# A change to a kernel

A Trainium2 kernel in raw Bass. Each change is traced through the code before it is run; then its result is given, and at the end why.

## The inputs

From the reference program:

~~~python
D_MODEL = 1024
BATCH = 1
SEQ = 256
DEPTH = 2
EPS = 1e-6
M_HEADS = 4
M_DH = D_MODEL // 8
M_W = M_HEADS * M_DH
M_CHUNK = 128
CONV_K = 4
B_HEADS = 8
B_DH = D_MODEL // 16
B_W = B_HEADS * B_DH
MOBA_BLOCK = 256
MOBA_TOPK = 3
MOBA_QCHUNK = 64
C_HEADS = 8
C_DH = D_MODEL // 16
C_VDH = 2 * C_DH
C_W = C_HEADS * C_VDH
C_QBLOCK = 128
PEER_HEADS = 8
PEER_NKEYS = 128
PEER_N = PEER_NKEYS * PEER_NKEYS
PEER_DK = 256
PEER_TOPK = 16
PEER_TOK_CHUNK = 128
IN_EVEN = 4 * M_W + 2 * M_HEADS + 3 * B_W
MIX_EVEN = M_W + B_W
IN_ODD = 4 * C_HEADS * C_DH + C_HEADS * C_VDH
N_EVEN = (DEPTH + 1) // 2
N_ODD = DEPTH // 2
DEPTH_2 = 1
HEAD_DIM = 64
MEM_LEN = 256
GRID_W = 64
NA_HEADS = D_MODEL // (2 * HEAD_DIM)
NA_WIN_ROWS = 8
NA_WIN_COLS = 16
DIL_PAIRS = ((128, 1), (512, 4), (2048, 16))
DIL_GROUPS = len(DIL_PAIRS)
DIL_HEADS_PER_GROUP = D_MODEL // (4 * HEAD_DIM)
DIL_HEADS = DIL_GROUPS * DIL_HEADS_PER_GROUP
DIL_BLOCK = 128
MEM_HEADS = 4
T5_BUCKETS = 32
T5_MAX_DIST = 1024
def setup_inputs(seed=0):
    out = dict(first_inputs(seed))
    for name, value in second_inputs(seed + 1).items():
        if name != "x":
            out[name + "_2"] = value
    return out
def setup_inputs(seed=0):
    import zlib
    import numpy as np
    out = dict(_drawn_inputs(seed))
    spreads = {}
    factors = {'norm_mix_g': 2.987,
     'ev_igate_b': 8.0,
     'ev_mnorm_g': 2.896,
     'ev_qn_g': 3.937,
     'ev_kn_g': 5.23,
     'od_qn_g': 4.071,
     'od_kn_g': 3.066,
     'g_mix_2': 2.908,
     'qk_gain_2': 3.791,
     't5_table_2': 3.173,
     'g_mem_2': 8.0,
     'b_r1_2': 50.44,
     'b_r2_2': 27.112,
     'od_onorm_g': 3.363,
     'na_rpb_2': 5.596,
     'g_ffn_2': 8.0}
    for name, (base, spread) in spreads.items():
        noise = np.random.default_rng([zlib.crc32(name.encode()), seed]).standard_normal(out[name].shape)
        drawn = base * np.exp(spread * noise) if base else spread * noise
        out[name] = jnp.asarray(drawn.astype(out[name].dtype))
    for name, factor in factors.items():
        out[name] = (out[name] * factor).astype(out[name].dtype)
    return out
~~~

## The kernel

This version passes the check below. Parts that the changes do not touch are left out, as marked.

~~~python
import math
from contextlib import ExitStack
import numpy as np
import concourse.bass as bass
from concourse import mybir
F32 = mybir.dt.float32
U32 = mybir.dt.uint32
ALU = mybir.AluOpType
ACT = mybir.ActivationFunctionType
AX = mybir.AxisListType
P = 128
HALF = P // 2
D = 1024
S = 256
T = S // P
KT = D // P
EPS = 1e-6
NEG = -1e30
RING = 4
CH = 512
M_HEADS, M_DH = 4, 128
B_HEADS, C_HEADS, NA_HEADS, MEM_HEADS = 8, 8, 8, 4
DIL_GROUPS, DIL_HPG = 3, 4
DIL_PAIRS = ((128, 1), (512, 4), (2048, 16))
GRID_W, NA_KR, NA_KC = 64, 15, 31
T5_BUCKETS, T5_MAX_DIST = 32, 1024
LAM_INIT = 0.8 - 0.6 * math.exp(-0.3)
PEER_H, NKEYS, TOPK = 8, 128, 16
PEER_N = NKEYS * NKEYS
SLOTS = PEER_H * TOPK
UNITS = T * PEER_H
PICKS = 2 * UNITS * TOPK
ROWS = 8
DIAGS = 8
# ... lines 35 to 43 stand in the diff
QUADS = N_EXP // QUAD
CAP = P // QUAD
FULL = CAP
PIECES = 12
C_ID, C_DIST, C_MASKT, C_NAM, C_BLK, C_IOTA = 0, 128, 512, 768, 832, 960
C_SEL = C_IOTA + P
C_N = C_SEL + 1
C_COND, C_GAIN, C_MIX1, C_CONV, C_GATE, C_GATEB, C_ROUTE = (C_N + o for o in (0, 8, 18, 26, 58, 122, 124))
C_ALL = C_ROUTE + 288
VECS = 20
MIX_VECS = (12, 13, 14, 15)
MIX_ORDER = ((0, 0), (1, 0), (0, 1), (1, 1), (2, 0), (3, 0), (2, 1), (3, 1))
VEC_PARTS = ((0, 0), (0, 2), (2, 3), (3, 5), (5, 6), (6, 8), (8, 10), (10, 12))
G_EVQ, G_EVK, G_ODQ, G_ODK, G_NAQ, G_NAK, G_DLQ, G_DLK, G_MMQ, G_MMK = range(10)
TW = 2 * S - 1
RW = 2 * GRID_W - 1
NDR = 7
def slope(h):
    return 2.0 ** (-8.0 * (h + 1) / 8)
def shape_constants():
    c = np.zeros((P, C_N), np.float32)
    p = np.arange(P)[:, None]
    c[:, C_ID:C_ID + P] = np.eye(P)
    dist = p + P - np.arange(3 * P)[None]
    c[:, C_DIST:C_DIST + 3 * P] = np.where(dist >= 0, dist, -NEG)
    c[:, C_MASKT:C_MASKT + S] = np.where(p <= np.arange(S)[None], 0, NEG)
    qc = p % GRID_W
    first = np.clip(qc - 8, 0, GRID_W - 16)
    kc = np.arange(GRID_W)[None]
    c[:, C_NAM:C_NAM + GRID_W] = np.where((kc >= first) & (kc < first + 16), 0, NEG)
    c[:, C_BLK:C_BLK + P] = (p // 64) == (np.arange(P)[None] // 64)
    c[:, C_IOTA:C_IOTA + P] = np.arange(P)[None]
    c[:, C_SEL:C_SEL + 1] = p % 32 == 0
    rel = np.arange(TW) - (S - 1)
    nb = T5_BUCKETS // 2
    exact = nb // 2
    n = np.abs(rel)
    nf = np.maximum(n, 1).astype(np.float32)
    large = exact + (np.log(nf / np.float32(exact)) / np.float32(math.log(T5_MAX_DIST / exact))
                     * np.float32(nb - exact)).astype(np.int32)
    bucket = (rel > 0) * nb + np.where(n < exact, n, np.minimum(large, nb - 1))
    onehot = np.zeros((T5_BUCKETS, TW), np.float32)
    onehot[bucket, np.arange(TW)] = 1
    dmask = np.zeros((DIL_HPG, DIL_GROUPS, TW), np.float32)
    for g, (win, dil) in enumerate(DIL_PAIRS):
        dmask[:, g] = np.where((rel % dil == 0) & (n <= win // 2), 0, NEG)
    return c, onehot, dmask
def weight_stream():
# ... lines 92 to 94 left out
    for n in (2, 3, 0, 1):
        slots.append(("ada", view("ada_w", 0, n * CH), [("part", n), ("quarters", n)]))
    vecs = [("vec", view("ada_w", l, n * CH), [("sum" if l == 0 or n >= 10 else "row", l, n)])
# ... lines 98 to 104 left out
    def vec(n):
# ... lines 106 to 108 left out
    vec(1)
    cols("in0", w, 0, 0)
    vec(1)
    cols("in0", w, 512, 4)
    vec(1)
    rows("in0", w, 1024, ("zn", 0))
    vec(1)
    rows("in0", w, 1536, ("zn", 512))
    vec(2)
    cols("in0", w, 2056, 8)
    vec(2)
    cols("in0", w, 2568, 12)
    vec(2)
    rows("in0", w, 3080, ("zn", 1024))
    vec(6)
    rows("out0", ("ev_w_out", 0), 0, ("y", 0))
    rows("out0", ("ev_w_out", 0), CH, ("y", CH))
    vec(4)
# ... lines 127 to 142 left out
def attention_segments(stage, v):
# ... lines 144 to 147 left out
    def unit(chunk, base, parts):
        u = len(units)
        units.append(dict(chunk=chunk, base=base, n=len(parts), first=len(segs)))
        for i, (qt, kt, b, bias, val) in enumerate(parts):
            segs.append(dict(u=u, i=i, q=qt[b:b + 64, :], k=kt[b:b + 64, :], bias=bias, v=val, first=i == 0,
                             last=i == len(parts) - 1, keys=(P, S) if bias[0] == "alibi" else (S, S)))
# ... lines 154 to 160 left out
def last_segments(v):
# ... lines 162 to 164 left out
    def seg(u, qt, kt, h, bias, val, home, free, low, first=True, last=True):
        b = 64 * (h % 2)
        segs.append(dict(u=u, base=64 * (u % 2), q=zt(qt + h // 2)[b:b + 64, :], k=zt(kt + h // 2)[b:b + 64, :], bias=bias, v=val,
                         home=home, free=free, low=low, first=first, last=last))
# ... lines 169 to 186 left out
def program(nc, a, out):
    ctx = ExitStack()
    with ctx:
# ... lines 190 to 239 left out
        rowbuf = [arena[:, 2048 * b:2048 * (b + 1)] for b in ROW_HOMES]
        ring1 = [mod[:, 0:2048], tk[:, 4096:6144]]
        ring2 = [work[:, :], ring1[1]]
        wq_home = [ring1[0], ring1[1], rowbuf[ROW_HOMES.index(2)], rowbuf[ROW_HOMES.index(3)], rowbuf[ROW_HOMES.index(4)],
# ... lines 244 to 264 left out
        gp = ctx.enter_context(nc.psum_tensor("gp", [P, 2, 512], F32))
# ... lines 266 to 276 left out
        gemm_done = sem("gemm_done")
        gemm_moved = sem("gemm_moved")
# ... lines 279 to 340 left out
        ada_spread = sem("ada_spread")
        ada_moved = sem("ada_moved")
# ... lines 343 to 368 left out
        a_y = sem("a_y")
        d_ysq = sem("d_ysq")
        d_yroot = sem("d_yroot")
        d_y = sem("d_y")
        lam_s = sem("lam_s")
        lam_e = sem("lam_e")
        lam_in = sem("lam_in")
        t5_in = sem("t5_in")
        t5_mm = sem("t5_mm")
        t5_sum = sem("t5_sum")
        bias_w = sem("bias_w")
        acc_done = sem("acc_done")
        bias_in = sem("bias_in")
        r_in = sem("r_in")
        r_mm = sem("r_mm")
        r_pre = sem("r_pre")
        r_exp = sem("r_exp")
        r_done = sem("r_done")
        p_in = [sem(f"p_in{i}") for i in range(AHEAD)]
        p_used = sem("p_used")
        e_up = sem("e_up")
        e_act = sem("e_act")
        e_sig = sem("e_sig")
        e_down = sem("e_down")
        e_acc = sem("e_acc")
        out_done = sem("out_done")
        rank_done = sem("rank_done")
        over_ready = sem("over_ready")
        over_sum = sem("over_sum")
        flag_ready = sem("flag_ready")
        sel_ready = sem("sel_ready")
        gath_done = sem("gath_done")
        selt_done = sem("selt_done")
        selt_moved = sem("selt_moved")
        xe_moved = sem("xe_moved")
        up_silu = sem("up_silu")
        up_act = sem("up_act")
        hid_turned = sem("hid_turned")
        hid_moved = sem("hid_moved")
        down_moved = sem("down_moved")
        scat_done = sem("scat_done")
        scat_read = sem("scat_read")
        slots = weight_stream()
        phase_slots = {}
        for n, (name, _, _) in enumerate(slots):
# ... lines 414 to 420 stand in the diff
            order = turns_of[kind]
            r = order[taken.get(kind, 0) % len(order)]
            taken[kind] = taken.get(kind, 0) + 1
            place.append(r)
            before.append(max((k for k in range(n) if place[k] == r), default=None))
            use.append(held[r])
            held[r] += 1
        in_order = list(phase_slots["ada"])
        for m, n in enumerate(phase_slots["in0"]):
            in_order += [n] + vec_slots[slice(*VEC_PARTS[m])]
        in_order += vec_slots[10:12]
        order = [(n, j) for n in in_order for j in range(len(slots[n][2]))]
# ... lines 433 to 440 stand in the diff
        group_of = {grp: g for g, grp in enumerate(order)}
        last_group = {}
        for (n, _), g in group_of.items():
            last_group[n if n == "query" else slots[n][0]] = g + 1
        g_n = len(order)
        def group_end(n):
            return group_of[n, len(slots[n][2]) - 1] + 1
        def blocks_weighed(i):
            return i + 1 - sum(k < i for k in MIX_VECS)
        def slot_free(engine, n):
            if n in mix_slots:
                engine.wait_ge(gemm_done, group_of[n, 0] + 1)
            elif n in vec_slots:
                engine.wait_ge(acc_done, blocks_weighed(vec_slots.index(n)))
            else:
                engine.wait_ge(gemm_done, group_end(n))
        def rows_left(r):
            return PICKS - ROWS + max(ROW_HOMES.index(2 * r), ROW_HOMES.index(2 * r + 1)) + 1
        NLOADS = 3
        THIRD = 3 * SLOTS
        def landed(n):
            return 16 * (n // ROWS + 1)
        def norm_count(n):
            return {0: 1, 2: 2}[n]
        def q_of(t, p):
            return WQ1 + PARTS * t + p
        def scores_of(l, t, head):
            return PEER_H * (2 * l + t) + (SECOND_ORDER.index(head) if (l, t) == (0, 1) else head)
        def ring_landed(q):
            return 16 * (q // 2 - 1)
        flat_y = y_g2[:, 0:T * D]
        stat = tk[:, 5888:6144]
        zero = tk[:, 5632:5632 + S]
        views = dict(zt=zt, zn=zn, memv=memv, dist=dist, dil_bias=dil_bias, na_bias=na_bias, flat_y=flat_y, flat_h=flat_h, work=work,
                     spare=mod[:, 2048:5120], stat=stat, zero=zero)
        att = {"moba": attention_segments("moba", views)}
        causal = att["moba"][1]
        causal_home = [work[:, CH * j:CH * (j + 1)] for j in range(4)] + [tk[:, CH * j:CH * (j + 1)] for j in range(3)] + [work[:, 0:CH]]
        last_segs, wide = last_segments(views)
        B0, U0 = len(att["moba"][1]), len(att["moba"][0])
        turned_last = [tk[:, 4608:5120], tk[:, 5120:5632], work[:, 2 * CH:3 * CH], work[:, 3 * CH:4 * CH]]
        den_last = stat[:, 64:96]
        CONVS = 6
        weighed_w = [zbuf[:, 4096 + CH * (i - 18):4096 + CH * (i - 17)] if i >= 18 else flat_h[:, CH * ((i + (i >= 16) * 2) % 4):CH * ((i + (i >= 16) * 2) % 4 + 1)]
# ... lines 485 to 576 left out
        earlier = gvec[:, P:2 * P]
# ... lines 578 to 610 left out
        def _(sync):
# ... lines 612 to 620 left out
            for n in range(vec_slots[18]):
# ... lines 622 to 633 left out
            for n in range(vec_slots[18], phase_slots["in2"][0]):
# ... lines 635 to 638 left out
            slot_free(sync, vec_slots[18])
# ... lines 640 to 644 left out
            sync.wait_ge(d_mm, SECOND_ORDER.index(5) + 1)
# ... lines 646 to 716 left out
        def _(pool):
# ... lines 718 to 778 left out
            for n in range(PICKS):
# ... lines 780 to 790 left out
                elif ROW_HOMES[b] in (2, 3, 4):
                    pool.wait_ge(gemm_done, group_of["query", ROW_HOMES[b]] + 1)
                else:
                    r = ROW_HOMES[b] // 2
# ... lines 795 to 810 left out
        def _(pe):
            def project(name, part=slice(None), tile=None):
                for n in phase_slots[name][part]:
                    _, _, groups = slots[n]
                    w = ring[:, place[n], :].rearrange("p (k c) -> p k c", k=KT)
                    if name not in ("vec", "mix") or tile == 0:
                        pe.wait_ge(w_landed[place[n]], 16 * (use[n] + 1))
                    for j, grp in enumerate(groups):
# ... lines 819 to 841 left out
                        elif grp[0] in ("sum", "row"):
                            i = vec_slots.index(n)
# ... lines 844 to 959 left out
            def last_values(p):
                for i in (2 * p, 2 * p + 1):
# ... lines 962 to 966 left out
                    for c in range(T):
                        rows, c0 = sg["v"]
                        mm = pe.matmul(op[sg["base"]:sg["base"] + 64, q % 2, 0:S], rows[:, c, c0:c0 + 64],
                                       turned_last[i % 4][:, c * S:(c + 1) * S],
                                       start=sg["first"] and c == 0, stop=sg["last"] and c == T - 1, skip_group_check=True)
                    mm.then_inc(o_done, 1)
            def last_projection():
                steps = [((), ()), ((0, 1), ()), ((2, 3), ()), ((4, 5), ()), ((6, 7), (0, 1)), ((8, 9), (2, 3))]
                for m, (sums, spreads) in enumerate(steps):
                    project("in2", slice(m, m + 1))
# ... lines 977 to 1053 left out
            def out0_tile0(m, k0, k1):
                n = phase_slots["out0"][m]
# ... lines 1056 to 1088 left out
            def mix(i):
                if i < len(MIX_ORDER):
                    k, j = MIX_ORDER[i]
                    project("mix", slice(k, k + 1), tile=j)
# ... lines 1093 to 1154 left out
            def first_query(head):
                g = group_of["query", head]
                w = wq_home[head].rearrange("p (k c) -> p k c", k=KT)
                pe.wait_ge(query_in(head), 16 if head < 2 or head == 4 else 32 if head < 4 else 48)
                pe.wait_ge(gemm_moved, g - 1)
                for c in range(2):
                    for k in range(KT):
                        mm = pe.matmul(gp[:, g % 2, c * P:(c + 1) * P], w[:, k, c * P:(c + 1) * P], hT[:, k, 0:P], start=k == 0, stop=k == KT - 1)
                mm.then_inc(gemm_done, 1)
            def second_query(head):
                q = SECOND_ORDER.index(head)
# ... lines 1166 to 1176 left out
            def score_part(l, t, head):
                n = scores_of(l, t, head)
                if (l, t) == (0, 0):
                    pe.wait_ge(gemm_moved, group_of["query", head] + 1)
                elif l == 0:
                    pe.wait_ge(d_moved, n % PEER_H + 1)
                else:
                    pe.wait_ge(d_moved, q_of(t, IN1 + OUT1 + head) + 1)
                if n >= 2:
                    pe.wait_ge(sub_moved, n - 1)
                for c in range(2):
                    mm = pe.matmul(sp_[:, n % 2, c * P:(c + 1) * P], zt1[:, n % 2, c, :], keysT[:, c, :], start=True, stop=True)
                mm.then_inc(sub_done, 1)
            summed = [0]
            def sum_row(n):
                if n % SLOTS == 0 and n:
                    pe.wait_ge(sum_read, n // SLOTS)
                pe.wait_ge(diag_ready, n + 1)
                for b in range(2):
                    for i in range(0, P, HALF):
                        o = (i + b * HALF) % P
                        mm = pe.matmul(op[o:o + HALF, b, :], diag[i:i + HALF, n % DIAGS, i:i + HALF],
                                       rowbuf[n % ROWS][i:i + HALF, D + b * 512:D + (b + 1) * 512],
                                       start=n % SLOTS == 0, stop=n % SLOTS == SLOTS - 1, skip_group_check=True)
                mm.then_inc(vsum, 1)
            def rows_to(n):
                while summed[0] < n:
                    sum_row(summed[0])
                    summed[0] += 1
            def spread_ada(i):
                m = 4 + i
                r = 32 * (m % 4)
                if i >= 2:
                    pe.wait_ge(ada_moved, i - 1)
                pe.matmul(gp[:, i % 2, :], quarter[r:r + 1, :].to_broadcast([1, P]), ada_rows[r:r + 1, m // 4, :],
                          start=True, stop=True).then_inc(ada_spread, 1)
            def spread_columns():
                pe.wait_ge(ada_moved, 6)
                for m in range(4):
                    r = 32 * m
                    bank = (gp, tp)[m // 2][:, m % 2, :]
                    for c in range(4):
                        mm = pe.matmul(bank[:, c:c + 1], ada_rows[r:r + 1, 0, c * P:(c + 1) * P], quarter[r:r + 1, :],
                                       start=True, stop=True)
                mm.then_inc(modc_mm, 1)
# ... lines 1222 to 1231 stand in the diff
                    if s >= 24 and (s - 24) % 4 == 0 and (s - 24) // 4 < 6:
                        spread_ada((s - 24) // 4)
                    if s == 50:
                        spread_columns()
                    if s == 84:
                        hT_ready()
                        pe.wait_ge(modc_moved, 1)
                    if 84 <= s < 84 + 2 * WQ1 and s % 2 == 0:
                        second_query(SECOND_ORDER[(s - 84) // 2])
                    if 87 <= s < 87 + 2 * WQ1 and s % 2 == 1:
                        score_part(0, 1, SECOND_ORDER[(s - 87) // 2])
            def turn_tile(src, t):
                for b in range(2):
                    for c in range(4):
                        k = 4 * b + c
                        mm = pe.transpose(tp[:, b, c * P:(c + 1) * P], src[:, t, k * P:(k + 1) * P], ident)
                    mm.then_inc(d_turned, 1)
            def part(t, p):
                q = q_of(t, p)
                w = ring1[q % 2].rearrange("p (k c) -> p k c", k=KT)
                bank = gp[:, q % 2, 0:S]
                tok = slice(P, S) if t else slice(0, P)
                pe.wait_ge(w1_in[q % 2], ring_landed(q))
                pe.wait_ge(d_moved, q - 1)
                if 8 <= p < 16:
                    for k in range(KT):
                        mm = pe.matmul(bank, hT[:, k, tok], w[:, k, :], start=k == 0, stop=k == KT - 1)
                else:
                    for c in range(2):
                        for k in range(KT):
                            mm = pe.matmul(bank[:, c * P:(c + 1) * P], w[:, k, c * P:(c + 1) * P], hT[:, k, tok],
                                           start=k == 0, stop=k == KT - 1)
                mm.then_inc(d_mm, 1)
            def sum_squares(t, j):
                pe.wait_ge(d_sq, 4 * t + j + 1)
                pe.matmul(sp_[32 * j:32 * (j + 1), 0, :], blk[:, 48:80], squares[j % 2], start=True, stop=True).then_inc(d_sqsum, 1)
            def spread_roots(t, j):
                pe.wait_ge(d_sqinv, t + 1)
                if j >= 2:
                    pe.wait_ge(d_qk, 4 * t + j - 1)
                for half in range(2):
                    r = 32 * j + 16 * half
                    mm = pe.matmul(tp[64 * half:64 * (half + 1), j % 2, :], ident[:, r:r + 1].to_broadcast([P, 64]), root64,
                                   start=True, stop=True)
# ... lines 1276 to 1306 left out
            def second_layer(t):
                base = SLOTS * (t + 1)
                for s in range(1, 103):
# ... lines 1310 to 1345 left out
                    if 87 <= s < 87 + 2 * WQ1 and s % 2 == 1:
                        score_part(1, t, (s - 87) // 2)
# ... lines 1348 to 1384 left out
                        rows_to(THIRD + 32 + 4 * j + 2 * half)
                        hT_ready()
                        memory_part(j, half)
                rows_to(THIRD + 41)
                pe.wait_ge(h_ready, 3 * T + 1)
                turn_rows(h[:, 0, :])
                for i in range(len(IN2_PARTS)):
                    rows_to(THIRD + 46 + 5 * i)
                    hT_ready()
                    tile0_part(i)
            pe.wait_ge(loaded, 16 * NLOADS)
            pe.wait_ge(c_ready, 1)
            project("ada")
            keep_clock("ada", 1)
            turn_first()
            hT_ready()
            for m in range(7):
                project("in0", slice(m, m + 1))
                if m == 0:
                    pe.wait_ge(t5_in, 16 * (NA_HEADS + 3))
                    for g in range(DIL_GROUPS):
                        mm = pe.matmul((tp if g < 2 else op)[0:DIL_HPG, g % 2, 0:TW], t5_tab[:, g * DIL_HPG:(g + 1) * DIL_HPG], t5_hot,
                                       start=True, stop=True)
                    mm.then_inc(t5_mm, 1)
                    gates()
                if m == 1:
                    gate_columns()
                project("vec", slice(*VEC_PARTS[m]))
            for i in range(len(QK["moba"])):
                head_sum("moba", i)
            project("vec", slice(10, 12))
            mlstm()
            causal_attention()
            pe.wait_ge(o_read, 3)
            out0_tile0(0, 4, 7)
            pe.wait_ge(o_read, 4)
            out0_tile0(0, 7, 8)
            out0_tile0(1, 4, 8)
            turn_keys(0)
            project("out0", slice(0, 1), tile=1)
            pe.wait_ge(h_ready, T + 1)
            turn_rows(h[:, 0, :])
            hT_ready()
            first_query(0)
            project("vec", slice(12, 14))
# ... lines 1430 to 1443 stand in the diff
            second_layer(0)
            second_layer(1)
            memory_rows()
            rows_to(PICKS)
            pe.wait_ge(d_moved, q_of(T, 2 + len(IN2_PARTS)))
            keep_clock("query", 6)
            turn_normed(1, 3 * T + 1)
            hT_ready()
            last_projection()
            last_attention()
            pe.wait_ge(o_read, 12)
            project("out2", tile=0)
            project("out2", slice(0, 1), tile=1)
            turn_normed(0, 4 * T + 1)
            project("out2", slice(1, 2), tile=1)
            hT_ready()
            route_tile(0)
            turn_normed(1, 5 * T + 1)
            hT_ready()
            route_tile(1).then_inc(r_mm, 1)
            keep_clock("out2", 4)
            def expert(s0, i):
                e2 = s0 // 3
                loop = [piece_landed(QUADS - 1, PIECES - 4 + r if r < 4 else r + 2) for r in range(MOE_RING)]
                for j in range(2):
                    pe.wait_ge(p_in[s0 + j], i * 16 + (loop[s0 + j] + 16))
                    w = moe_slot[s0 + j].rearrange("p (k c) -> p k c", k=KT)
                    for b in range(2):
                        if not (isinstance(i, int) and e2 == 0):
                            pe.wait_ge(e_act, i * 4 + (2 * e2 + b - 1))
                        bank = (sp_ if j == 0 else gp)[:, b, :]
                        for c in range(2):
                            f = 2 * b + c
                            for k in range(KT):
                                mm = pe.matmul(bank[:, c * S:(c + 1) * S], w[:, k, f * P:(f + 1) * P], hT[:, k, :],
                                               start=k == 0, stop=k == KT - 1)
                        mm.then_inc(e_up, 1)
                pe.wait_ge(p_in[s0 + 2], i * 16 + (loop[s0 + 2] + 16))
                w = moe_slot[s0 + 2].rearrange("p (k c) -> p k c", k=4)
                pe.wait_ge(e_act, i * 4 + (2 * e2 + 2))
                for t in range(T):
                    for n in range(2):
                        if not (isinstance(i, int) and e2 == 0):
                            pe.wait_ge(e_acc, i * 8 + (4 * e2 + 2 * t + n - 3))
                        bank = (tp if t == 0 else op)[:, n, :]
# ... lines 1489 to 1510 left out
            def up(p):
# ... lines 1512 to 1516 left out
                for j in range(2):
                    for kk in range(4):
# ... lines 1519 to 1524 left out
                        for k in range(2):
                            for e in range(QUAD):
                                c = slice(e * CAP, (e + 1) * CAP)
# ... lines 1528 to 1557 left out
            def down(p):
# ... lines 1559 to 1561 left out
                for b in range(4):
# ... lines 1563 to 1565 left out
                    for f in range(4):
                        for e in range(QUAD):
                            c = slice(e * CAP, (e + 1) * CAP)
# ... lines 1569 to 1589 left out
            last = QUADS - 1
            up(last)
            scatter(last - 1)
            turn_sel(last, True)
            turn_hidden(last)
            down(last)
# ... lines 1596 to 1604 left out
        def _(act):
# ... lines 1606 to 1610 left out
            def move(name, part=slice(None), tile=None):
                for n in phase_slots[name][part]:
                    for i, grp in enumerate(slots[n][2]):
                        if tile is not None and i != tile:
                            continue
                        g = group_of[n, i]
                        act.wait_ge(gemm_done, g + 1)
                        bank = gp[:, g % 2, :]
                        if grp[0] == "part":
                            dst = (mix_part if name == "mix" else ada_part)[grp[1] % 2]
                        elif grp[0] == "quarters":
                            dst = mod[:, grp[1] * CH:(grp[1] + 1) * CH]
                        elif grp[0] == "sum":
                            _, l, m = grp
                            dst = mod[:, m * CH:(m + 1) * CH] if m < 10 else g2[:, l, (m - 10) * CH:(m - 9) * CH]
                        elif grp[0] in ("row", "fold"):
                            r = 32 * (grp[2] % 4)
                            dst, bank = ada_rows[r:r + 1, grp[2] // 4, :], bank[r:r + 1, :]
                        elif grp[0] == "cols":
                            dst = zt2(grp[2])
                        elif grp[0] == "tile1":
                            dst = chunks(grp[3], grp[2])[:, :, P:S]
                            bank = bank[:, 0:grp[2] * P].rearrange("p (c n) -> p c n", c=grp[2])
                        elif grp[0] == "rows1":
                            dst, bank = zn[:, 1, grp[2]:grp[2] + S], bank[:, 0:S]
                        else:
                            buf, c0 = grp[2]
                            dst = (zn if buf == "zn" else y)[:, grp[1], c0:c0 + CH]
                        act.activation(dst, bank, ACT.Copy).then_inc(gemm_moved, 1)
# ... lines 1640 to 1666 left out
            def last_projection():
                for m in range(6):
                    move("in2", slice(m, m + 1))
# ... lines 1670 to 1676 left out
                move("in2", slice(6, 7))
# ... lines 1678 to 1680 left out
                move("in2", slice(7, 8))
# ... lines 1682 to 1760 left out
            def mix(i):
                if i < len(MIX_ORDER):
                    k, j = MIX_ORDER[i]
                    move("mix", slice(k, k + 1), tile=j)
# ... lines 1765 to 1775 left out
                act.activation(mo_sig, zn[:, :, 512:1024], ACT.Sigmoid).then_inc(sig_done, 1)
            def move_keys(l):
                act.wait_ge(keys_t, l + 1)
                act.activation(keysT, sp_[:, 1, 0:S].rearrange("p (c n) -> p c n", c=2), ACT.Copy).then_inc(keys_m, 1)
            def move_scores(l, t, head):
                n = scores_of(l, t, head)
                act.wait_ge(sub_done, n + 1)
                if l + t:
                    act.wait_ge(idx_ready, PEER_H * (2 * l + t - 1) + head + 1)
                act.activation(sub[:, head, :, :], sp_[:, n % 2, 0:S].rearrange("p (c n) -> p c n", c=2), ACT.Copy).then_inc(sub_moved, 1)
            def move_query(t, q):
                if t == 0:
                    g = group_of["query", q]
                    act.wait_ge(gemm_done, g + 1)
                else:
                    g = q
                    act.wait_ge(d_mm, q + 1)
                act.activation(zt1[:, q % 2, :, :], gp[:, g % 2, 0:S].rearrange("p (c n) -> p c n", c=2),
                               ACT.Copy).then_inc(d_moved if t else gemm_moved, 1)
            def exp_scores(u):
                act.wait_ge(top_ready, u + 1)
                part = gate[:, col(TOPK * u):col(TOPK * u) + TOPK]
                act.activation(part, part, ACT.Exp).then_inc(gate_e, 1)
            weighed = [0]
            def weigh_row(n):
                c = col(n)
                act.wait_ge(udot, n + 1)
                link(act.activation(gelu[:, c:c + 1], dots[:, c:c + 1], ACT.Gelu))
                if n % TOPK == 0:
                    act.wait_ge(gate_ready, n // TOPK + 1)
                link(act.activation(coef[:, c:c + 1], gelu[:, c:c + 1], ACT.Copy, scale=gate[:, c:c + 1]))
                if n >= DIAGS:
                    act.wait_ge(vsum, n - DIAGS + 1)
                act.activation(diag[:, n % DIAGS, :], ident, ACT.Copy, scale=coef[:, c:c + 1]).then_inc(diag_ready, 1)
                phase, row = divmod(n, SLOTS)
                u = EXP_ROWS[min(phase, 1)].get(row)
                if u is not None:
                    exp_scores(PEER_H * phase + u)
            def rows_to(n):
                while weighed[0] < n:
                    weigh_row(weighed[0])
                    weighed[0] += 1
            def tile_root(n):
                act.wait_ge(d_sumsq, n + 1)
                act.activation(small[:, 21:22], small[:, 20:21], ACT.Sqrt).then_inc(d_root, 1)
# ... lines 1821 to 1830 stand in the diff
                        move_turned_rows(1)
                    if s >= 26 and (s - 26) % 4 == 0 and (s - 26) // 4 < 6:
                        i = (s - 26) // 4
                        act.wait_ge(ada_spread, i + 1)
                        act.activation(mod[:, (4 + i) * CH:(5 + i) * CH], gp[:, i % 2, :], ACT.Copy).then_inc(ada_moved, 1)
                    if s == 51:
                        act.wait_ge(modc_mm, 1)
                        for m in range(4):
                            ins = act.activation(modc[:, 4 * m:4 * m + 4], (gp, tp)[m // 2][:, m % 2, 0:4], ACT.Copy)
                        ins.then_inc(modc_moved, 1)
                    if 85 <= s < 85 + 2 * WQ1 and s % 2 == 1:
                        move_query(1, (s - 85) // 2)
                    if 88 <= s < 88 + 2 * WQ1 and s % 2 == 0:
                        move_scores(0, 1, SECOND_ORDER[(s - 88) // 2])
                    if s in (98, 106, 114, 122):
                        exp_scores(PEER_H + (s - 98) // 8)
            def move_turned_tile(t, first, shifted):
                for b in range(2):
                    act.wait_ge(d_turned, first + b + 1)
                    dst = hT[:, 4 * b:4 * b + 4, t * P:(t + 1) * P]
                    if not shifted:
                        act.activation(dst, tp[:, b, :].rearrange("p (c n) -> p c n", c=4), ACT.Copy).then_inc(d_hT, 1)
                        continue
                    act.wait_ge(modc_ready, 1)
                    for c in range(4):
                        k = 4 * b + c
                        ins = act.activation(dst[:, c, :], tp[:, b, c * P:(c + 1) * P], ACT.Identity,
                                             scale=modc[:, KT + k:KT + k + 1], bias=modc[:, k:k + 1])
                    ins.then_inc(d_hT, 1)
            def move_part(t, p):
                q = q_of(t, p)
                tok = slice(t * P, (t + 1) * P)
                src = gp[:, q % 2, 0:S]
                pair = src.rearrange("p (c n) -> p c n", c=2)
                act.wait_ge(d_mm, q + 1)
                if p < 4:
                    ins = act.activation(zq[:, 2 * p:2 * p + 2, :], pair, ACT.Copy)
                elif p < 8:
                    ins = act.activation(zk[:, 2 * (p - 4):2 * (p - 4) + 2, tok], pair, ACT.Copy)
                elif p < IN1:
                    ins = act.activation(zv[:, t, S * (p - 8):S * (p - 7)], src, ACT.Copy)
                elif p < IN1 + OUT1:
                    ins = act.activation(y[:, t, S * (p - IN1):S * (p - IN1 + 1)], src, ACT.Copy)
                else:
                    ins = act.activation(zt1[:, p % 2, :, :], pair, ACT.Copy)
# ... lines 1876 to 1897 left out
            def second_layer(t):
                base = SLOTS * (t + 1)
                for s in range(2, 126):
# ... lines 1901 to 1933 left out
                    if 88 <= s < 88 + 2 * WQ1 and s % 2 == 0:
                        move_scores(1, t, (s - 88) // 2)
# ... lines 1936 to 1956 left out
                rows_to(THIRD + 41)
                act.wait_ge(d_mm, q_of(T, 2))
                act.activation(memv, gp[:, 1, :].rearrange("p (t n) -> p t n", t=T), ACT.Copy).then_inc(d_moved, 1)
                rows_to(THIRD + 43)
                move_turned_rows(0)
                for i, (_, kind, z) in enumerate(IN2_PARTS):
                    rows_to(THIRD + 47 + 5 * i)
                    q = q_of(T, 2 + i)
                    act.wait_ge(d_mm, q + 1)
                    src = gp[:, q % 2, 0:S]
                    if kind == "rows":
                        ins = act.activation(zn[:, 0, z:z + S], src, ACT.Copy)
                    else:
                        ins = act.activation(chunks(z, 2)[:, :, 0:P], src.rearrange("p (c n) -> p c n", c=2), ACT.Copy)
                    ins.then_inc(d_moved, 1)
            act.wait_ge(loaded, 16 * NLOADS)
            act.activation(cact, cact, ACT.Silu).then_inc(c_ready, 1)
            norm(0)
            move("ada")
            move_turned()
            for m in range(7):
                move("in0", slice(m, m + 1))
                if m == 0:
                    gates_in()
                    gates_rest()
                    gates_out()
                if m == 1:
                    move_gates()
                move("vec", slice(*VEC_PARTS[m]))
                if m in (1, 2):
                    for c in range(4 * m - 4, 4 * m):
                        silu(c)
            head_norms("moba")
            move("vec", slice(10, 12))
            mlstm()
            causal_attention()
            move("out0", tile=0)
            move_keys(0)
            tile_root(0)
            move("out0", slice(0, 1), tile=1)
            move_turned_rows(0)
            move_query(0, 0)
            move("vec", slice(12, 14))
            move_scores(0, 0, 0)
# ... lines 2001 to 2015 stand in the diff
            second_layer(0)
            second_layer(1)
            memory_rows()
            rows_to(PICKS)
            half_square(1, 0, x_ready, 4 * T)
            half_square(1, 1, x_ready, 4 * T + 1)
            half_root(2 + 2 * T + 1)
            move_turned_rows(1)
            last_projection()
            last_attention()
            out2_group = [[group_of[n, t] + 1 for n in phase_slots["out2"]] for t in range(T)]
            half_square(0, 0, gemm_moved, out2_group[0][0])
            half_square(0, 1, gemm_moved, out2_group[0][1])
            half_root(4 + 2 * T)
            half_square(1, 0, gemm_moved, out2_group[1][0])
            move_turned_rows(0)
            half_square(1, 1, gemm_moved, out2_group[1][1])
            half_root(4 + 2 * T + 1)
            move_turned_rows(1)
            act.wait_ge(r_pre, 1)
            act.activation(route[:, 128:138], route[:, 128:138], ACT.Exp).then_inc(r_exp, 1)
            def expert(e2, i):
                for b in range(2):
                    act.wait_ge(e_up, i * 8 + (4 * e2 + b + 1))
                    if not (isinstance(i, int) and e2 == 0):
                        act.wait_ge(e_act, i * 4 + (2 * e2 + b - 1))
                    act.activation(uT[:, 2 * b:2 * b + 2, :], sp_[:, b, :].rearrange("p (c n) -> p c n", c=2),
                                   ACT.Silu).then_inc(e_sig, 1)
            def move_first_pair():
                act.wait_ge(gath_done, 1)
                act.activation(xe[:, 0:4, :], op[:, 0, :].rearrange("p (k n) -> p k n", n=P), ACT.Copy).then_inc(xe_moved, 1)
                act.wait_ge(gath_done, 2)
                act.activation(xe[:, 4:8, :], op[:, 1, :].rearrange("p (k n) -> p k n", n=P), ACT.Copy).then_inc(xe_moved, 1)
            def move_pair(p):
                act.wait_ge(gath_done, p + 2)
                act.activation(xe, op[:, :, :].rearrange("p b (k n) -> p (b k) n", n=P), ACT.Copy).then_inc(xe_moved, 1)
            def silu(p):
                act.wait_ge(p_used, p * PIECES + 8)
                act.activation(hid_rows, gp[:, 0, :], ACT.Silu).then_inc(up_silu, 1)
            def move_hidden(p):
                act.wait_ge(hid_turned, p + 1)
                act.activation(hid, gp[:, 0, :].rearrange("p (f n) -> p f n", f=4), ACT.Copy).then_inc(hid_moved, 1)
            def move_sel(p):
                for t in range(T):
# ... lines 2060 to 2080 left out
            last = QUADS - 1
            silu(last)
            move_sel(last)
            move_hidden(last)
# ... lines 2085 to 2092 left out
        def _(v):
# ... lines 2094 to 2098 left out
            def input_norm():
# ... lines 2100 to 2110 left out
                for half in range(2):
                    c = slice(half * CH, (half + 1) * CH)
                    v.wait_ge(gemm_moved, group_end(phase_slots["ada"][half]))
# ... lines 2114 to 2117 left out
                for half in range(2):
                    c = slice(half * CH, (half + 1) * CH)
                    v.wait_ge(gemm_moved, group_end(phase_slots["ada"][2 + half]))
# ... lines 2121 to 2249 left out
            def weigh(i, k0=0, k1=KT):
                n = vec_slots[i]
# ... lines 2252 to 2254 left out
                if 4 <= i < 12:
                    v.wait_ge(gemm_done, group_end(vec_slots[i - 4]))
# ... lines 2257 to 2310 left out
            def mlstm():
                v.wait_ge(gates_c, 1)
                v.wait_ge(bias_w, 48)
                v.wait_ge(gemm_done, group_end(vec_slots[11]))
# ... lines 2315 to 2373 left out
            def first_residual(t):
                v.wait_ge(gemm_moved, group_of[phase_slots["out0"][-1], t] + 1)
# ... lines 2376 to 2388 left out
            def pick_round(rows, best, where, r):
                part = slice(8 * r, 8 * r + 8)
# ... lines 2391 to 2475 left out
            def first_layer_rows():
                for s in range(2, 125):
                    rows_to(s)
                    if s == 12:
                        v.wait_ge(gemm_done, group_end(vec_slots[VECS - 1]))
# ... lines 2481 to 2572 left out
            def last_residual(t, b):
                g = group_of[phase_slots["out2"][b], t]
                c = slice(b * CH, (b + 1) * CH)
# ... lines 2576 to 2581 left out
            def last_norm(t):
# ... lines 2583 to 2586 left out
                for b in range(2):
                    c = slice(b * CH, (b + 1) * CH)
# ... lines 2589 to 2599 left out
            def last_retrieved():
# ... lines 2601 to 2603 left out
                for b in range(2):
                    c = slice(b * CH, (b + 1) * CH)
# ... lines 2606 to 2776 left out
            def select(p):
                for e2 in range(QUAD):
                    for t in range(T):
                        def at(q):
                            return q[:, t, p * QUAD + e2:p * QUAD + e2 + 1] if isinstance(p, int) else q[:, t, bass.ds(p * QUAD + e2, 1)]
                        c = slice(e2 * CAP, (e2 + 1) * CAP)
# ... lines 2783 to 2812 left out
            last = QUADS - 1
            take_up(last)
            add_pair(last - 1)
# ... lines 2816 to 2892 left out
~~~

## The check

Each version is built for the chip and then run in the instruction-level simulator with its race detector on. The run must end, and the outputs must be finite and agree with the reference within bounds. A version can fail by a data race, a semaphore race, a deadlock, NaN or inf, wrong values, a read of memory that it has not written, or a refusal by the build. The simulator fills memory that was never written with NaN and refuses most reads of bytes that still belong to an earlier tile.

## Change 1, to the kernel above

~~~diff
--- before.py
+++ after.py
@@ -35,9 +35,10 @@
 IN1, OUT1, WQ1 = 12, 4, 8
 PARTS = IN1 + OUT1 + WQ1
 N_EXP, N_GRP, PER_GRP = 32, 4, 8
-ROW_HOMES = (5, 2, 3, 4, 6, 7, 0, 1)
+ROW_HOMES = (5, 0, 1, 2, 6, 7, 3, 4)
 SECOND_ORDER = (0, 1, 5, 6, 7, 2, 3, 4)
 KEPT = (0, 1, 5, 6, 7)
+QUERY_ROWS = (8, 13, 18)
 MOE_RING = 6
 AHEAD = 8
 QUAD = 4
@@ -414,7 +415,7 @@
             phase_slots.setdefault(name, []).append(n)
         mix_slots = phase_slots["mix"]
         vec_slots = sorted(phase_slots["vec"] + mix_slots)
-        turns_of = dict(ada=(2, 0, 3, 1), vec=(2, 3), lead=(0, 1), last=(1, 2, 3, 0))
+        turns_of = dict(ada=(2, 0, 3, 1), vec=(2, 3), lead=(0, 1), last=(0, 3, 1, 2))
         place, before, use, taken, held = [], [], [], {}, [0] * RING
         for n, (name, _, _) in enumerate(slots):
             kind = name if name == "ada" else "vec" if name in ("vec", "mix") else "last" if name in ("in2", "out2") else "lead"
@@ -433,8 +434,8 @@
         order += [(mix_slots[k], j) for k, j in MIX_ORDER]
         first_out, second_out = phase_slots["out0"]
         order += [(first_out, 0), (second_out, 0), (first_out, 1)]
-        order += [("query", 0), (vec_slots[16], 0), (vec_slots[17], 0), ("query", 1), ("query", 2), (vec_slots[18], 0)]
-        order += [("query", 3), ("query", 4), (second_out, 1), (vec_slots[19], 0)]
+        order += [("query", 0), (vec_slots[16], 0), (vec_slots[17], 0), ("query", 1), (second_out, 1), ("query", 2), (vec_slots[18], 0)]
+        order += [("query", 3), ("query", 4), (vec_slots[19], 0)]
         order += [("query", head) for head in range(5, PEER_H)]
         order += [(n, j) for n in phase_slots["in2"] for j in range(len(slots[n][2]))]
         order += [(n, t) for t in range(T) for n in phase_slots["out2"]]
@@ -1222,10 +1223,10 @@
             def first_layer_rows():
                 for s in range(2, 103):
                     rows_to(s - 1)
-                    if s in (2, 4, 6):
-                        first_query(4 + s // 2)
-                    if s in (4, 6, 8):
-                        score_part(0, 0, 3 + s // 2)
+                    if s in QUERY_ROWS:
+                        first_query(5 + QUERY_ROWS.index(s))
+                    if s - 5 in QUERY_ROWS:
+                        score_part(0, 0, 5 + QUERY_ROWS.index(s - 5))
                     if s == 24:
                         pe.wait_ge(h_ready, T + 2)
                         turn_rows(h[:, 1, :])
@@ -1430,14 +1431,14 @@
             pe.wait_ge(keys_m, 1)
             score_part(0, 0, 0)
             first_query(1)
+            project("out0", slice(1, 2), tile=1)
+            score_part(0, 0, 1)
             first_query(2)
             project("vec", slice(14, 15))
-            score_part(0, 0, 1)
+            score_part(0, 0, 2)
             first_query(3)
-            score_part(0, 0, 2)
+            score_part(0, 0, 3)
             first_query(4)
-            score_part(0, 0, 3)
-            project("out0", slice(1, 2), tile=1)
             score_part(0, 0, 4)
             project("vec", slice(15, 16))
             first_layer_rows()
@@ -1821,10 +1822,10 @@
             def first_layer_rows():
                 for s in range(2, 126):
                     rows_to(s)
-                    if s in (3, 5, 7):
-                        move_query(0, 4 + s // 2)
-                    if s in (5, 7, 9):
-                        move_scores(0, 0, 3 + s // 2)
+                    if s - 3 in QUERY_ROWS:
+                        move_query(0, 5 + QUERY_ROWS.index(s - 3))
+                    if s - 7 in QUERY_ROWS:
+                        move_scores(0, 0, 5 + QUERY_ROWS.index(s - 7))
                     if s == 14:
                         tile_root(1)
                     if s == 26:
@@ -2001,15 +2002,15 @@
             move_query(0, 1)
             act.wait_ge(lam_s, 1)
             act.activation(small[:, 42:44], small[:, 40:42], ACT.Exp).then_inc(lam_e, 1)
+            move("out0", slice(1, 2), tile=1)
+            move_scores(0, 0, 1)
             move_query(0, 2)
             move("vec", slice(14, 15))
-            move_scores(0, 0, 1)
-            move_query(0, 3)
             move_scores(0, 0, 2)
             exp_scores(0)
+            move_query(0, 3)
+            move_scores(0, 0, 3)
             move_query(0, 4)
-            move_scores(0, 0, 3)
-            move("out0", slice(1, 2), tile=1)
             move_scores(0, 0, 4)
             move("vec", slice(15, 16))
             first_layer_rows()
~~~

### Trace

1. The diff, hunk by hunk.
 - `ROW_HOMES` becomes (5,0,1,2,6,7,3,4): which 2048-column arena piece holds gathered row n%8. `QUERY_ROWS=(8,13,18)` is new.
 - `turns_of["last"]` becomes (0,3,1,2): ring slots of `in2` and `out2`.
 - `order`: `(second_out,1)` moves from before vec 19 to between query 1 and query 2.
 - PE `first_layer_rows`: queries 5..7 at s=8,13,18; scores 5..7 at s=13,18,23.
 - PE before the rows: `project("out0", slice(1,2), tile=1)` comes earlier; scores 1 to 3 shift.
 - ACT `first_layer_rows`: `move_query` 5..7 at s=11,16,21; `move_scores` 5..7 at s=15,20,25.
 - ACT before the rows: the matching reorder. `gp`, `sp_`, `zt1`, `sub`, `gemm_done`, `gemm_moved`, `sub_done` and `sub_moved` are touched.

2. Does the arena piece match its guard? A ring slot holds 8*512 = 4096 columns, so home h lies in slot h//2. Lead slots alternate (0,1): seven `in0` use 0,1,0,1,0,1,0, then `out0` uses 1 and 0. Hence `second_out` is in slot 0 (homes 0,1) and `first_out` in slot 1 (homes 2,3). The twenty vec and mix slots alternate 2,3, so vec 18 is in slot 2 and vec 19 in slot 3. Query heads 2,3,4 use `rowbuf[ROW_HOMES.index(2)]` and so on, which still resolve to arena homes 2,3,4. The query weights therefore do not move.

3. First gathers on Pool: row 1 now goes to home 0 and row 2 to home 1, over `second_out`. The branch taken is `r = ROW_HOMES[b] // 2`, the branch these homes took before; its wait is left out. Rows 3, 6 and 7 take `pool.wait_ge(gemm_done, group_of["query", ROW_HOMES[b]] + 1)` with homes 2, 3 and 4, exactly the head whose weights lie there. Row 0 keeps home 5. All the matching matmuls are issued before `first_layer_rows`, and none of them waits on a gathered row in the printed lines, so a Pool queue in order cannot block them.

4. Reuse at the end: `rows_left(r)` takes the largest index of a slot's two homes. Slot 0: indices 1,2, giving 2. Slot 3: 4,5, giving 5. Slot 1: 3,6, giving 6. Slot 2: 7,0, giving 7. The rising order is 0,3,1,2, the new tuple. The old table gave slots 1,2,3,0 by the same rule. The wait itself is computed from the table, so it follows the homes. `place`, `before` and `use` are computed too; PE reads `ring[:, place[n], :]` behind `16 * (use[n] + 1)`.

5. `out2` now lands in slots 0 and 3, formerly 1 and 2. Do the MoE pieces that follow assume fixed slots? The definition of `moe_slot` and the guards of the first pieces are left out; nothing printed decides this.

6. Does issue order equal `order`? PE: query 0, vec 16, vec 17, query 1, out 1 tile 1, query 2, vec 18, query 3, query 4, vec 19, then 5,6,7. (`slice(12,14)` of `phase_slots["vec"]` is `vec_slots` 16 and 17, because mix takes 12..15.) `order` lists the same sequence. ACT moves: query 0, 16, 17, query 1, out 1 tile 1, query 2, 18, query 3, query 4, 19. All three agree, so `g % 2` alternates banks and counts stay monotone. For `first_query` the wait `gemm_moved >= g-1` frees the bank used two groups earlier.

7. `zt1` has two halves. `move_query(2)` overwrites half 0 after `move_scores(0)` waited `sub_done >= 1`. `move_query(3)` follows `move_scores(1)`, and `move_query(4)` follows `move_scores(2)`. In the rows, query 5 (s=11) follows scores 3 and 4; query 6 (s=16) follows scores 4; query 7 (s=21) follows scores 5 (s=15). Each overwrite has its reader's completion behind it.

8. `sp_`: `score_part(n)` waits `sub_moved >= n-1`. Score 1 waits for query 1's move and comes after `keys_m`, so the key data in `sp_[:,1]` is gone. Score 5 at s=13 needs 4 moved, score 6 needs 5, score 7 needs 6, which ACT does at s=15. All are available.

9. Can PE and ACT block each other? PE at s=8 has summed 7 rows, then issues query 5. ACT at s=11 has weighed 11 rows; row 10 needs vsum 3. It then moves query 5. PE at s=13 needs `diag_ready` 12, given by ACT at s=12, after the move. PE issues query 6 (needs group vec 19 moved), then score 5. ACT at s=15: row 14 needs vsum 7, present. ACT at s=16 moves query 6. PE at s=18 needs 17 diags, from ACT s=17. ACT at s=20 needs vsum 12 for row 19; s=21 moves query 7. PE at s=23 needs 22 diags, from ACT s=22; score 7 follows. ACT at s=25: row 24 needs vsum 17. No cycle arises.

10. Is `gp` free at s=24, where `spread_ada(0)` has no wait for i<2? Score 7 at s=23 already waits `gemm_moved >= group_of["query",7]+1`, and query 7 is the last group before `in2`. Every bank is drained. That also holds for `spread_ada(1)` at s=28.

11. hT: queries 5..7 read columns 0:P. `move_turned_rows(1)` at ACT s=26 follows query 7's move at s=21, and heads 5..7 are in `KEPT`, so their weights stay until the second tile at s=84.

12. The vector engine still takes scores 5..7. Were it to pick head 5 before row 14, ACT would wait on udot and the vector engine on `sub_moved` 6: a cycle. The pick schedule and `EXP_ROWS` are left out. The printed need is late: `weigh_row` needs the gate of unit 5 only at row 80. Score 5 moves at s=15, with long slack.

13. The early `out0` tile 1: it writes `y[:,1,512:1024]`, beside the half already written by `out0` slot 0 tile 1. `first_residual(t)` waits `gemm_moved, group_of[phase_slots["out0"][-1], t] + 1`, recomputed. `exp_scores(0)` still follows `move_scores(0)`, `(1)` and `(2)`; query 3 now comes after it, and unit 0 does not need query 3. Whether y's tile 1 served as scratch meanwhile is not printed.

14. Weighing: the riskiest new access is the gather of rows 1 and 2 into homes 0 and 1 over `second_out`; its weights are finished before query 2 and the computed slot wait covers it. The hidden pick rows, the MoE slots and scratch use of `y` are the remaining doubts. No printed line leads to a fault, so the forecast is a pass.

Verdict before the run: it passes the check (chance of passing: 77 in 100).

### Result

The version passed the check. It also gave the right result on a Trainium2 chip.

## Why change 1 passed

A near version failed with a data race:

~~~text
PsumBankConflict: PSUM bank conflict (core 0): Activation READ(gp) and the earlier PE WRITE(gp) both use PSUM bank 0, partitions 0-31, and nothing orders them: the earlier instruction is PE instruction #725 and engine Activation is only synchronized with PE instructions through #716.
Prior Instruction I-3700 :  PE Matmult wait:S[ada_moved]>=1 out=[dt.float32@gp_set:[[1024, 128], [1, 512]]] in=[dt.float32@ada_rows_set+98816:[[1536, 1], [1, 512]], dt.float32@cst_set+97152:[[1501, 1], [0, 128]]] start_tensor_calc=True stop_tensor_calc=True tile_size=(32, 128) tile_position=(64, 0)  update:S[ada_spread]++1
[cut]
~~~

From that version to this one:

~~~diff
--- before.py
+++ after.py
@@ -39,5 +39,5 @@
 SECOND_ORDER = (0, 1, 5, 6, 7, 2, 3, 4)
 KEPT = (0, 1, 5, 6, 7)
-QUERY_ROWS = (12, 30, 44)
+QUERY_ROWS = (8, 13, 18)
 MOE_RING = 6
 AHEAD = 8
~~~

The weak place is `gp`, shared by the queries and `spread_ada`. `spread_ada(i)` writes `gp[:, i % 2, :]` and waits on `ada_moved` only when `i >= 2`; it never waits on `gemm_moved`. It is safe only if every query issued before it has already been read out of the bank it writes. With `QUERY_ROWS = (8, 13, 18)` the last query is issued at s=18, and score 7 at s=23 waits `pe.wait_ge(gemm_moved, group_of["query", head] + 1)`. That holds PE until ACT's move of query 7 at s=21 completes, before `spread_ada(0)` at s=24.

The near version had `(12, 30, 44)`. The message names a PE write waiting `S[ada_moved]>=1` at `tile_position=(64, 0)`: i=2, so m=6, r=64, bank 0, at s=32. There query 6 is issued at s=30, ACT moves it at s=33, and score 6 comes only at s=35, after the write. The reader is `move_query(0, 6)`: from #716 to #725 the printed code issues four matmuls for row 29, four for row 30 and then this write, so #716 is query 6's last matmul. ACT waited for that matmul, but nothing made PE wait for the read. The message gives the missing order; draining all queries before s=24, as the new rows do, supplies it. The Trainium skill's PSUM page says two engines on one bank and quadrant collide rather than queue.

The trace in hindsight. The forecast was right. Step 10 decided it: score 7 at s=23 waits for query 7's move, so both `gp` banks are drained before s=24; the near version fails exactly where that is lost. Step 14 nevertheless called the gather into homes 0 and 1 the riskiest access. Steps 3, 5, 12 and 13 rested on left-out lines: the Pool slot wait, the MoE slots, the vector engine's pick rows and scratch use of `y`. The simulator pass settles those doubts for the simulator; the chip run gave a right result as well.

To carry over. When work is moved to other rows of an interleaved schedule, list each later writer of the same PSUM banks that does not wait on that work's semaphore, and check that some wait issued earlier on the writer's engine covers the last read.
